# A change to a kernel

A Trainium2 kernel in raw Bass. Each change is traced through the code before it is run; then its result is given, and at the end why.

## The inputs

From the reference program:

~~~python
D_MODEL = 1024
BATCH = 1
SEQ = 256
DEPTH = 2
GRID_W = 64
N_HEADS = 8
KV_HEADS = 2
HEAD_DIM = 64
Q_PER_KV = N_HEADS // KV_HEADS
AXIS_DIM = HEAD_DIM // 2
ROPE_THETA = 10000.0
Q_BLOCK = 128
Q_DIM = N_HEADS * HEAD_DIM
KV_DIM = KV_HEADS * HEAD_DIM
CONV_CH = D_MODEL // 2
CONV_WIDTH = 31
IN_PROJ_DIM = Q_DIM + 2 * KV_DIM + 2 * CONV_CH
MIX_DIM = Q_DIM + CONV_CH
POOL_WINDOWS = (2, 4, 8, 16)
POOL_GROUPS = len(POOL_WINDOWS)
POOL_GC = D_MODEL // POOL_GROUPS
FFN_DIM = 2816
N_EXPERTS = 8
TOP_K = 2
EXPERT_DIM = 3584
PLE_DIM = 256
EPS = 1e-6
kernel_name = "hybrid_attn_conv_pool_moe_encoder"
_drawn_inputs = setup_inputs
def setup_inputs(seed: int = 0) -> dict:
    key = jax.random.key(seed)
    ks = iter(jax.random.split(key, 40))
    n_even = (DEPTH + 1) // 2
    n_odd = DEPTH // 2
    f32 = jnp.float32
    def nrm(shape, scale):
        return jax.random.normal(next(ks), shape, f32) * scale
    def gain(shape):
        return 1.0 + 0.05 * jax.random.normal(next(ks), shape, f32)
    return {
        "x": nrm((BATCH, SEQ, D_MODEL), 1.0),
        "p": nrm((DEPTH, BATCH, SEQ, PLE_DIM), 1.0),
        "norm_mix": gain((DEPTH, D_MODEL)),
        "norm_ffn": gain((DEPTH, D_MODEL)),
        "w_in": nrm((n_even, D_MODEL, IN_PROJ_DIM), D_MODEL ** -0.5),
        "q_norm": gain((n_even, HEAD_DIM)),
        "k_norm": gain((n_even, HEAD_DIM)),
        "conv_w": nrm((n_even, CONV_WIDTH, CONV_CH), CONV_WIDTH ** -0.5),
        "conv_b": nrm((n_even, CONV_CH), 0.02),
        "conv_ln_g": gain((n_even, CONV_CH)),
        "conv_ln_b": nrm((n_even, CONV_CH), 0.02),
        "w_out": nrm((n_even, MIX_DIM, D_MODEL), MIX_DIM ** -0.5),
        "ffn_wg": nrm((n_even, D_MODEL, FFN_DIM), D_MODEL ** -0.5),
        "ffn_wu": nrm((n_even, D_MODEL, FFN_DIM), D_MODEL ** -0.5),
        "ffn_wd": nrm((n_even, FFN_DIM, D_MODEL), FFN_DIM ** -0.5),
        "pool_w": nrm((n_odd, POOL_GROUPS, POOL_GC, POOL_GC), POOL_GC ** -0.5),
        "pool_scale": gain((n_odd, D_MODEL)),
        "router_w": nrm((n_odd, D_MODEL, N_EXPERTS), D_MODEL ** -0.5),
        "moe_wg": nrm((n_odd, N_EXPERTS, D_MODEL, EXPERT_DIM), D_MODEL ** -0.5),
        "moe_wu": nrm((n_odd, N_EXPERTS, D_MODEL, EXPERT_DIM), D_MODEL ** -0.5),
        "moe_wd": nrm((n_odd, N_EXPERTS, EXPERT_DIM, D_MODEL), EXPERT_DIM ** -0.5),
        "ple_norm": gain((DEPTH, D_MODEL)),
        "ple_gate_w": nrm((DEPTH, D_MODEL, D_MODEL), D_MODEL ** -0.5),
        "ple_proj": nrm((DEPTH, PLE_DIM, D_MODEL), PLE_DIM ** -0.5),
    }
def setup_inputs(seed=0):
    import zlib
    import numpy as np
    out = dict(_drawn_inputs(seed))
    spreads = {}
    factors = {'q_norm': 5.538, 'k_norm': 8.0, 'conv_b': 2.82, 'conv_ln_b': 3.522, 'ple_norm': 2.721}
    for name, (base, spread) in spreads.items():
        noise = np.random.default_rng([zlib.crc32(name.encode()), seed]).standard_normal(out[name].shape)
        drawn = base * np.exp(spread * noise) if base else spread * noise
        out[name] = __import__('jax').numpy.asarray(drawn.astype(out[name].dtype))
    for name, factor in factors.items():
        out[name] = (out[name] * factor).astype(out[name].dtype)
    return out
~~~

## The kernel

This version passes the check below. Parts that the changes do not touch are left out, as marked.

~~~python
import concourse.bass as bass
import numpy as np
from concourse import mybir
F32 = mybir.dt.float32
F32R = mybir.dt.float32r
I32 = mybir.dt.int32
U32 = mybir.dt.uint32
ALU = mybir.AluOpType
ACT = mybir.ActivationFunctionType
AX = mybir.AxisListType
P = 128
D = 1024
SEQ = 256
T = SEQ // P
KT = D // P
GRID_W = 64
HEADS, KV_HEADS, HEAD_DIM = 8, 2, 64
HALF = HEAD_DIM // 2
QK = (HEADS + KV_HEADS) * HEAD_DIM
CONV_CH, CONV_W = 512, 31
CT = CONV_CH // P
PAD = CONV_W // 2
# ... lines 23 to 28 left out
ROWS = 4
PIECE = 1024
CHUNK = 4 * PIECE
RING = 7
AHEAD = 4
FREE_AFTER = 4
NOWHERE = -1000.0
C_IDENT, C_IOTA, C_MEAN, C_ONES, C_BEFORE, C_COS, C_SIN, C_END = 0, 128, 256, 384, 512, 640, 704, 768
V_GAINS, V_CONV_W = 0, 6 * KT
V_CONV_B = V_CONV_W + CT * CONV_W
# ... lines 39 to 45 stand in the diff
        n = 4 if (j + 1) * COLS <= FFN else 2
        if j < groups:
            out += [("ffn_wg", "col", j, n), ("ffn_wu", "col", j, n)]
        if j >= 1:
            n = 4 if j * COLS <= FFN else 2
# ... lines 51 to 57 left out
        if j < groups:
            out += [("moe_wg", j), ("moe_wu", j)]
        if j >= 1:
            out.append(("moe_wd", j - 1))
    return out
# ... lines 63 to 71 stand in the diff
XP = 4 * NX
ITERS = 2 * NE
FIRST = [sum(c[3] for c in DENSE[:n]) for n in range(ND + 1)]
PB = FIRST[ND]
PT = PB + ITERS * XP
# ... lines 77 to 82 left out
    before = [m for m in range(n) if slot_of(m) == slot_of(n)]
    return FIRST[before[-1] + 1] if before else None
XSLOT = [slot_of(ND + i) for i in range(NX)]
# ... lines 86 to 88 left out
def kernel_program(nc, a, out):
    def sb(name, shape, dt=F32):
        return nc.alloc_sbuf_tensor(name, shape, dt)
    def sem(name):
        return nc.alloc_semaphore(name)
# ... lines 94 to 98 left out
    mT_hi = sb("mT_hi", [P, KT, SEQ], F32R)
    mT_lo = sb("mT_lo", [P, KT, SEQ], F32R)
    h = sb("h", [P, T, D])
    tok = sb("tok", [P, T, D])
    misc = sb("misc", [P, 2304])
# ... lines 104 to 106 left out
    conv_w = vec[:, V_CONV_W:V_CONV_B].rearrange("p (c w) -> p c w", c=CT)
    conv_b, ln_g, ln_b = vec[:, V_CONV_B:V_LN_G], vec[:, V_LN_G:V_LN_B], vec[:, V_LN_B:V_ROUTER]
# ... lines 109 to 111 left out
    rstd = sb("rstd", [P, 6, T])
    eps = sb("eps", [P, 1])
    s_small = sb("s_small", [P, 64])
# ... lines 115 to 121 left out
    ident = cst[:, C_IDENT:C_IOTA]
    iota = cst[:, C_IOTA:C_MEAN]
    mean_mat = cst[:, C_MEAN:C_ONES]
    ones_mat = cst[:, C_ONES:C_BEFORE]
    before_mat = cst[:, C_BEFORE:C_COS]
    cos = cst[:, C_COS:C_SIN].rearrange("p (t f) -> p t f", t=T)
    sin = cst[:, C_SIN:C_END].rearrange("p (t f) -> p t f", t=T)
    scratch = ring[:, FREE_AFTER:RING, :].rearrange("p s n -> p (s n)")
    taken = [0]
    def carve(n):
        taken[0] += n
        assert taken[0] <= (RING - FREE_AFTER) * CHUNK
        return scratch[:, taken[0] - n:taken[0]]
    qk = carve(T * QK).rearrange("p (t n) -> p t n", t=T)
    qk_gain = carve(QK)
# ... lines 137 to 142 stand in the diff
    probT = carve(2 * 512).rearrange("p (b k n) -> p b k n", b=2, k=T)
    upad = carve(CT * (SEQ + 2 * PAD)).rearrange("p (c n) -> p c n", c=CT)
    conv = carve(CT * SEQ).rearrange("p (c n) -> p c n", c=CT)
    sq = rope4[:, 0:T * QK].rearrange("p (t n) -> p t n", t=T)
    rope = rope4.rearrange("p (t q n f) -> p t q n f", t=T, q=4, f=HALF)
    sig_b = scratch[:, taken[0] - CT * SEQ - CT * (SEQ + 2 * PAD) - 1024:
# ... lines 149 to 158 stand in the diff
    scale_row = misc[:, 0:D]
    x_act = misc[:, 0:512]
    y_sb = misc[:, 512:1536]
    pick = misc[:, 1536:1792].rearrange("p (t n) -> p t n", t=T)
    pick_gated = misc[:, 1792:2048].rearrange("p (t n) -> p t n", t=T)
    spread = misc[:, 2048:2304]
    Y = nc.alloc_psum_tensor("Y", [P, 4, 512], F32)
    G = nc.alloc_psum_tensor("G", [P, 4, 512], F32)
    G8 = G[:, :, :].rearrange("p b (k n) -> p (b k) n", k=2)
# ... lines 168 to 171 left out
    slot_in = [sem(f"slot_in{i}") for i in range(RING)]
    hi_done, lo_done, pe_piece = sem("hi_done"), sem("lo_done"), sem("pe_piece")
    small_in, p_in, band_in, scale_in = sem("small_in"), sem("p_in"), sem("band_in"), sem("scale_in")
    x_in = [sem(f"x_in{t}") for t in range(T)]
    eps_set = sem("eps_set")
    h_ready = sem("h_ready")
    warm = sem("warm")
    ss_done, std_done, rstd_done, tok_done = sem("ss_done"), sem("std_done"), sem("rstd_done"), sem("tok_done")
    tr_done, nhi_done, nlo_done = sem("tr_done"), sem("nhi_done"), sem("nlo_done")
    qkv_copied, qk_ss, qk_std, qk_rot = sem("qkv_copied"), sem("qk_ss"), sem("qk_std"), sem("qk_rot")
    qk_tr, qk_tr_copied = sem("qk_tr"), sem("qk_tr_copied")
    sig_done, glu_done, pads_set = sem("sig_done"), sem("glu_done"), sem("pads_set")
    conv_v, diag_a, diag_p, conv_mm_a, conv_mm_p, conv_out = sem("conv_v"), sem("diag_a"), sem("diag_p"), sem("conv_mm_a"), sem("conv_mm_p"), sem("conv_out")
    sc_done, neg_done, exp_done, nrm_done = sem("sc_done"), sem("neg_done"), sem("exp_done"), sem("nrm_done")
# ... lines 186 to 191 stand in the diff
    rw_hi_done, rw_lo_done, logit_mm, route_v, gap_exp = sem("rw_hi_done"), sem("rw_lo_done"), sem("logit_mm"), sem("route_v"), sem("gap_exp")
    mask_done, rank_mm, tabs_done = sem("mask_done"), sem("rank_mm"), sem("tabs_done")
    pick_done = sem("pick_done")
    gath_mm, xhi_done, xlo_done = sem("gath_mm"), sem("xhi_done"), sem("xlo_done")
    xsilu, xmul = sem("xsilu"), sem("xmul")
    at_mm, at_hi, at_lo = sem("at_mm"), sem("at_hi"), sem("at_lo")
    y_out, sp_mm, sp_out, scat_mm, scat_add = sem("y_out"), sem("sp_mm"), sem("sp_out"), sem("scat_mm"), sem("scat_add")
    last_mm, tail_in = sem("last_mm"), sem("tail_in")
    chain_v, chain_a, chain_p = sem("chain_v"), sem("chain_a"), sem("chain_p")
    stored = sem("stored")
    w_in = a["w_in"][0].rearrange("(k p) n -> p k n", p=P)
    def dense_source(name, kind, j, pieces):
# ... lines 204 to 213 left out
        rows = m[j * ROWS * P:(j * ROWS + pieces) * P, :]
# ... lines 215 to 225 left out
    def _(sp):
        def load(n_slot, src, rows, width):
            dst = ring[:, n_slot, 0:rows * width].rearrange("p (r n) -> p r n", r=rows)
            sp.dma_start(dst, src).then_inc(slot_in[n_slot], 16)
        for t in range(T):
            sp.dma_start(h[:, t, :], a["x"][0, t * P:(t + 1) * P, :]).then_inc(x_in[t], 16)
        for n, chunk in enumerate(DENSE):
# ... lines 233 to 239 stand in the diff
            with sp.Fori(first, last) as it:
                for i, (name, j) in enumerate(EXPERT):
                    before = PB + 4 * (i - RING + 1) if i >= RING else FIRST[ND - RING + i + 1]
                    sp.wait_ge(lo_done, it * XP + before)
                    load(XSLOT[i], *moe_source(name, j, it - base))
        def tail_load(m):
            k0 = sum(TAIL_GATE[:m])
            off = 2 * PIECE if m == 0 else 0
            dst = ring[:, XSLOT[m], off:off + TAIL_GATE[m] * PIECE].rearrange("p (r n) -> p r n", n=D)
# ... lines 249 to 253 left out
            sp.wait_ge(tail_in, 16)
            load(XSLOT[0], a["ple_proj"][1].rearrange("(r p) n -> p r n", p=P), 2, D)
        expert_loads(0, NE, 0)
        sp.wait_ge(tabs_done, 1)
        n_most = sp.value_load(most[0:1, 0:1])
        with sp.If(n_most > P):
            expert_loads(NE, ITERS, NE)
            sp.wait_ge(lo_done, PT + 4 * (1 - RING))
            tail_load(0)
        with sp.Else():
            sp.wait_ge(lo_done, PB + NE * XP + 4 * (1 - RING))
            tail_load(0)
            for s in range(RING):
                i0 = XSLOT.index(s)
                sp.wait_ge(slot_in[s], 16 * (XFILL[i0] - 1 + PER * NE + (s == XSLOT[0])))
                sp.sem_inc(slot_in[s], 16 * PER * NE)
            sp.nop()
        for m in (1, 2):
            sp.wait_ge(lo_done, PT + 4 * (m - RING + 1))
# ... lines 273 to 278 left out
    def _(act):
        small = [(cst[:, :], a["consts"]), (vec[:, :], a["vectors"]),
                 (qk_gain, a["qk_gain"].broadcast_to([P, QK]))]
        for dst, src in small:
            act.dma_start(dst, src).then_inc(small_in, 16)
        n_small = 16 * 3
        def hi(n, chunk_sem=None, value=None, where=None):
            if chunk_sem is not None:
                act.wait_ge(chunk_sem, value)
            act.activation(hi_ring[:, n % AHEAD, :], where, ACT.Copy).then_inc(hi_done, 1)
        did = [0]
        def hi_upto(last):
            while did[0] <= min(last, PB - 1):
                n = did[0]
                c = max(m for m in range(ND) if FIRST[m] <= n)
                s = slot_of(c)
                if n >= AHEAD:
                    act.wait_ge(pe_piece, n - AHEAD + 1)
                off = (n - FIRST[c]) * PIECE
                hi(n, slot_in[s], 16 * fills_of(c), ring[:, s, off:off + PIECE])
                did[0] += 1
            for q in range(max(did[0] - PB, 0), last - PB + 1):
                act.wait_ge(pe_piece, PB + q - AHEAD + 1)
                hi(PB + q, slot_in[XSLOT[0]], 16 * XFILL[0], ring[:, XSLOT[0], q * PIECE:(q + 1) * PIECE])
                did[0] += 1
        def norm(i):
            act.activation(std[:, i, 0:1], eps[:, 0:1], ACT.Sqrt).then_inc(warm, 1)
            act.wait_ge(warm, i + 1)
            for t in range(T):
                act.wait_ge(h_ready, T * i + t + 1) if i else act.wait_ge(x_in[t], 16)
                act.activation(tok[:, t, :], h[:, t, :], ACT.Square, accum_out=ss[:, i, t:t + 1]).then_inc(ss_done, 1)
            act.wait_ge(ss_done, T * (i + 1))
            act.activation(std[:, i, :], ss[:, i, :], ACT.Sqrt, bias=eps[:, 0:1], scale=1.0 / D).then_inc(std_done, 1)
        def norm_hi(i, bank=G8):
            for k in range(KT):
                act.wait_ge(tr_done, KT * i + (k | 1) + 1)
                act.activation(xT_hi[:, k, :], bank[:, k, :], ACT.Copy, scale=gains[:, i, k:k + 1]).then_inc(nhi_done, 1)
        act.wait_ge(eps_set, 1)
        norm(0)
# ... lines 318 to 345 stand in the diff
                    act.activation(prob[:, i % 2, t, :], Y[:, i % 2, t * SEQ:(t + 1) * SEQ], ACT.Exp,
                                   bias=s_small[:, 44 + 2 * (i % 2) + t:45 + 2 * (i % 2) + t], scale=HEAD_DIM ** -0.5,
                                   accum_out=s_small[:, 48 + 2 * (i % 2) + t:49 + 2 * (i % 2) + t]).then_inc(exp_done, 1)
            if 1 <= i <= HEADS:
                act.wait_ge(pt_done, i)
                act.activation(probT[:, (i - 1) % 2, :, :],
                               Y[:, 2 + (i - 1) % 2, :].rearrange("p (k n) -> p k n", k=2), ACT.Copy).then_inc(pt_copied, 1)
            if i >= 3 and i % 2 == 1:
                c = (i - 3) // 2
                act.wait_ge(o_done, c + 1)
                act.activation(mT_hi[:, c, :], G[:, c % 2, 0:SEQ], ACT.Copy).then_inc(o_hi, 1)
        for c, done in ((2, conv_mm_p), (3, conv_mm_a)):
            act.wait_ge(done, CONV_W)
# ... lines 359 to 375 stand in the diff
        last_group = max(c[2] for c in DENSE if c[0] == "ffn_wg")
        act.dma_start(p_tok[0], a["p"][0, 0].rearrange("(t p) n -> p t n", p=P)).then_inc(p_in, 16)
        for n in range(6, ND):
            name, _, j, pieces = DENSE[n]
            if not name.startswith("ffn"):
                continue
            if (name, j) == ("ffn_wd", last_group):
                p_high(0)
# ... lines 384 to 393 stand in the diff
                act.activation(mT_hi[:, b:b + f, :], ffn_act[:, 0:f, :], ACT.Copy).then_inc(fhi, 1)
        def gate(i, norm_i, gate_end):
            act.wait_ge(pe_piece, gate_end)
            act.wait_ge(rstd_done, norm_i + 1)
            for t in range(T):
                act.activation(tok[:, t, :], Y[:, 2 * t:2 * t + 2, :].rearrange("p b n -> p (b n)"), ACT.Sigmoid,
                               scale=rstd[:, norm_i, t:t + 1]).then_inc(sig_gate, 1)
# ... lines 401 to 410 left out
        act.dma_start(scale_row, a["pool_scale"][0:1, :].broadcast_to([P, D])).then_inc(scale_in, 16)
        hi_upto(PB - 1 + AHEAD)
        act.activation(rw_hi[:, :, :], rw, ACT.Copy).then_inc(rw_hi_done, 1)
# ... lines 414 to 417 left out
        def gathered_hi(value):
            act.wait_ge(gath_mm, value)
            for k in range(KT):
                src = (G[:, 3, :], Y[:, 2, :])[k // 4][:, (k % 4) * P:(k % 4 + 1) * P]
                act.activation(xg_hi[:, k, :], src, ACT.Copy, scale=gains[:, 4, k:k + 1]).then_inc(xhi_done, 1)
# ... lines 423 to 481 left out
    def _(dve):
        chain = [0]
        def link(ins):
            chain[0] += 1
            ins.then_inc(chain_v, 1)
            dve.wait_ge(chain_v, chain[0])
# ... lines 488 to 491 left out
        def lo_upto(last):
            while did[0] <= last:
                n = did[0]
                dve.wait_ge(hi_done, n + 1)
                if n < PB:
                    c = max(m for m in range(ND) if FIRST[m] <= n)
                    off = (n - FIRST[c]) * PIECE
                    lo(n, ring[:, slot_of(c), off:off + PIECE])
                else:
                    lo(n, ring[:, XSLOT[0], (n - PB) * PIECE:(n - PB + 1) * PIECE])
                did[0] += 1
        def factor(i):
            dve.wait_ge(std_done, i + 1)
            dve.reciprocal(rstd[:, i, :], std[:, i, :]).then_inc(rstd_done, 1)
        def norm(i):
            factor(i)
            dve.wait_ge(rstd_done, i + 1)
            for t in range(T):
                dve.tensor_scalar(tok[:, t, :], h[:, t, :], rstd[:, i, t:t + 1], None, ALU.mult).then_inc(tok_done, 1)
        def norm_lo(i, bank=G8):
            for k in range(KT):
                dve.wait_ge(nhi_done, KT * i + (k | 1) + 1)
                dve.scalar_tensor_tensor(out=xT_lo[:, k, :], in0=bank[:, k, :], scalar=gains[:, i, k:k + 1],
                                         in1=xT_hi[:, k, :].bitcast(F32), op0=ALU.mult, op1=ALU.subtract).then_inc(nlo_done, 1)
        def add_rows(i):
            for t in range(T):
                dve.tensor_tensor(h[:, t, :], h[:, t, :], Y[:, 2 * t:2 * t + 2, :].rearrange("p b n -> p (b n)"),
                                  ALU.add).then_inc(h_ready, 1)
            dve.wait_ge(h_ready, T * (i + 1))
        dve.memset(eps[:, :], EPS).then_inc(eps_set, 1)
        for t in range(T):
            dve.wait_ge(x_in[t], 16)
        dve.sem_inc(h_ready, T)
# ... lines 525 to 562 stand in the diff
        dve.wait_ge(glu_done, 1)
        taps = [(k, c) for k in range(CONV_W) for c in range(2)]
        def tap(n):
            k, c = taps[n]
            if k == 0:
                dve.tensor_scalar(conv[:, c, :], upad[:, c, 0:SEQ], conv_w[:, c, 0:1], conv_b[:, c:c + 1],
                                  ALU.mult, ALU.add).then_inc(conv_v, 1)
            else:
                dve.wait_ge(conv_v, n - 1)
# ... lines 572 to 577 stand in the diff
                dve.wait_ge(sc_done, i + 1)
# ... lines 579 to 585 stand in the diff
            if i < HEADS:
                dve.wait_ge(exp_done, T * (i + 1))
                link(dve.reciprocal(s_small[:, 52 + 2 * b:54 + 2 * b], s_small[:, 48 + 2 * b:50 + 2 * b]))
                for t in range(T):
                    ins = dve.tensor_scalar(prob[:, b, t, :], prob[:, b, t, :], s_small[:, 52 + 2 * b + t:53 + 2 * b + t], None, ALU.mult)
                ins.then_inc(nrm_done, 1)
            if i >= 3 and i % 2 == 1:
                c = (i - 3) // 2
                dve.wait_ge(o_hi, c + 1)
                dve.tensor_tensor(mT_lo[:, c, :], G[:, c % 2, 0:SEQ], mT_hi[:, c, :].bitcast(F32), ALU.subtract).then_inc(o_lo, 1)
        while nt < len(taps):
            tap(nt)
# ... lines 598 to 614 stand in the diff
        last_group = max(c[2] for c in DENSE if c[0] == "ffn_wg")
        for n in range(6, ND):
            name, _, j, pieces = DENSE[n]
            if not name.startswith("ffn"):
                continue
# ... lines 620 to 625 stand in the diff
                dve.wait_ge(fsilu, j + 1)
                dve.tensor_tensor(ffn_act[:, 0:pieces, :], ffn_act[:, 0:pieces, :], G8[:, 4:4 + pieces, :], ALU.mult).then_inc(fmul, 1)
                dve.wait_ge(fhi, j + 1)
                dve.tensor_tensor(mT_lo[:, b:b + pieces, :], ffn_act[:, 0:pieces, :], mT_hi[:, b:b + pieces, :].bitcast(F32),
# ... lines 630 to 636 stand in the diff
                link(dve.tensor_tensor(tok[:, t, :], tok[:, t, :], G[:, 2 * t:2 * t + 2, :].rearrange("p b n -> p (b n)"), ALU.mult))
                ins = dve.tensor_tensor(h[:, t, :], h[:, t, :], tok[:, t, :], ALU.add)
                ins.then_inc(gated if i else h_ready, 1)
        norm_lo(2, Y8)
        lo_upto(FIRST[g0 + 1] - 1 + AHEAD)
# ... lines 642 to 644 left out
        dve.wait_ge(h_ready, T * 4)
# ... lines 646 to 649 left out
        dve.tensor_tensor(rw_lo[:, :, :], rw, rw_hi[:, :, :].bitcast(F32), ALU.subtract).then_inc(rw_lo_done, 1)
        dve.wait_ge(pe_piece, PB)
        dve.wait_ge(scale_in, 16)
        for t in range(T):
            dve.tensor_tensor(tok[:, t, :], Y[:, 2 * t:2 * t + 2, :].rearrange("p b n -> p (b n)"), scale_row, ALU.mult).then_inc(scaled, 1)
        dve.wait_ge(scaled, T)
        for t in range(T):
            dve.tensor_tensor(h[:, t, :], h[:, t, :], tok[:, t, :], ALU.add).then_inc(h_ready, 1)
        norm_lo(4)
        factor(4)
        dve.wait_ge(rstd_done, 5)
# ... lines 661 to 706 left out
        link(dve.scalar_tensor_tensor(out=rank1, in0=ranks, scalar=-NOWHERE, in1=mask, op0=ALU.add, op1=ALU.mult))
# ... lines 708 to 784 left out
        factor(5)
        tail_upto(9)
        gate(1)
    @block.gpsimd
    def _(pool):
# ... lines 790 to 800 stand in the diff
        pool.memset(tok[:, :, :], 0.0).then_inc(scat_add, 1)
    @block.tensor
    def _(pe):
        def piece(n, last):
            last.then_inc(pe_piece, 1)
# ... lines 806 to 809 left out
        def norm(i, bank=G8):
            src = h if i in RAW else tok
            if bank is Y8:
                pe.wait_ge(h_ready, T * (i + 1))
            for t in range(T):
                if i in RAW:
                    pe.wait_ge(h_ready, T * i + t + 1)
                else:
                    pe.wait_ge(tok_done, T * SCALED.index(i) + t + 1)
                for k in range(KT):
# ... lines 820 to 834 stand in the diff
                piece(n0 + s, ins)
            return ins
        def cols_channels(n0, pieces, bank0, width, i):
            per = PIECE // width
            tiles = width // P
            pe.wait_ge(nlo_done, KT * (i + 1))
            for s in range(pieces):
                pe.wait_ge(lo_done, n0 + s + 1)
                w_hi, w_lo = piece_at(hi_ring, n0 + s, width), piece_at(lo_ring, n0 + s, width)
                for r in range(per):
                    k = s * per + r
                    for f in range(tiles):
                        ins = three(G8[:, 2 * bank0 + f, :], w_hi[:, r, f * P:(f + 1) * P], w_lo[:, r, f * P:(f + 1) * P],
                                    xT_hi[:, k, :], xT_lo[:, k, :], k == 0 and f % 2 == 0, k == KT - 1)
                piece(n0 + s, ins)
            return ins
        def rows(n, s_hi, s_lo, bank, first, last):
            pe.wait_ge(lo_done, n + 1)
            w_hi, w_lo = hi_ring[:, n % AHEAD, :], lo_ring[:, n % AHEAD, :]
            for t in range(T):
                for c in range(2):
                    ins = three(bank[:, 2 * t + c, :], s_hi[:, t * P:(t + 1) * P], s_lo[:, t * P:(t + 1) * P],
                                w_hi[:, c * 512:(c + 1) * 512], w_lo[:, c * 512:(c + 1) * 512], first, last)
            piece(n, ins)
# ... lines 859 to 868 stand in the diff
            for t in range(T):
                ins = pe.transpose(Y[:, c // 2, (c % 2) * SEQ + t * P:(c % 2) * SEQ + (t + 1) * P],
                                   rot[:, t, c * P:(c + 1) * P], ident)
        ins.then_inc(qk_tr, 1)
        pe.wait_ge(qk_tr_copied, 2)
        for i in range(HEADS + 2):
            if i < HEADS:
                if i >= 2:
                    pe.wait_ge(exp_done, T * (i - 1))
                lo_p = (i % 2) * HEAD_DIM
                for t in range(T):
# ... lines 880 to 891 stand in the diff
                if hd >= 2:
                    pe.wait_ge(pt_copied, hd - 1)
                for k in range(T):
                    for t in range(T):
                        ins = pe.transpose(Y[:, 2 + hd % 2, k * SEQ + t * P:k * SEQ + (t + 1) * P],
# ... lines 897 to 909 left out
                    ins.then_inc(o_done, 1)
        pe.wait_ge(o_lo, 4)
        pe.wait_ge(conv_v, CONV_W * 2)
        pe.wait_ge(conv_out, 2)
# ... lines 914 to 929 stand in the diff
            for k in range(2):
                for t in range(T):
                    ins = pe.transpose(G8[:, 2 + k, t * P:(t + 1) * P], p_tok[i][:, t, k * P:(k + 1) * P], ident)
            ins.then_inc(ptok_tr, 1)
        last_group = max(c[2] for c in DENSE if c[0] == "ffn_wg")
        norm(1)
        for n in range(6, ND):
# ... lines 937 to 944 stand in the diff
                cols_channels(FIRST[n], pieces, 2, COLS * pieces // 4, 1)
# ... lines 946 to 951 stand in the diff
                    rows(FIRST[n] + f, mT_hi[:, b, :], mT_lo[:, b, :], Y, j == 0 and f == 0, j * COLS + (f + 1) * P == FFN)
        def ple(i, norm_i, first):
            pe.wait_ge(p_lo, i + 1)
            for k in range(2):
                rows(first + k, pT_hi[i][:, k, :], pT_lo[i][:, k, :], G, k == 0, k == 1)
            norm(norm_i, Y8)
            pe.wait_ge(nlo_done, KT * (norm_i + 1))
            for k in range(KT):
                rows(first + 2 + k, xT_hi[:, k, :], xT_lo[:, k, :], Y, k == 0, k == KT - 1)
        ple(0, 2, FIRST[[n for n in range(ND) if DENSE[n][0] == "proj0"][0]])
        pe.wait_ge(tok_done, T * 3)
        pe.wait_ge(band_in, 16)
        for k in range(KT):
            for t in range(T):
                ins = pe.matmul(G8[:, k, :], tok[:, t, k * P:(k + 1) * P], bands[:, t, k // 2, :], start=(t == 0), stop=(t == T - 1))
            ins.then_inc(tr_done, 1)
        for s in range(2):
            n = FIRST[ND - 1] + s
            pe.wait_ge(lo_done, n + 1)
            w_hi, w_lo = piece_at(hi_ring, n, 256), piece_at(lo_ring, n, 256)
            for r in range(4):
                g, k = 2 * s + r // 2, 4 * s + r
                pe.wait_ge(nlo_done, KT * 3 + k + 1)
# ... lines 975 to 979 left out
        pe.wait_ge(nlo_done, KT * 5)
# ... lines 981 to 992 left out
        pe.matmul(Y[:, 2, 0:NE], ones_mat, mask[:, 1, :], start=False, stop=True).then_inc(rank_mm, 1)
        def gather():
            for k in range(KT):
                dst = (G[:, 3, :], Y[:, 2, :])[k // 4][:, (k % 4) * P:(k % 4 + 1) * P]
# ... lines 997 to 1079 left out
def host_constants():
# ... lines 1081 to 1088 left out
    row, col = (pos // GRID_W).astype(np.float32), (pos % GRID_W).astype(np.float32)
# ... lines 1090 to 1126 left out
~~~

## The check

Each version is built for the chip and then run in the instruction-level simulator with its race detector on. The run must end, and the outputs must be finite and agree with the reference within bounds. A version can fail by a data race, a semaphore race, a deadlock, NaN or inf, wrong values, a read of memory that it has not written, or a refusal by the build. The simulator fills memory that was never written with NaN and refuses most reads of bytes that still belong to an earlier tile. The race detector takes semaphore waits and drains, with what follows from them, as order. Queue order serves between TensorE's matmuls and transposes, except in the row-tile case below; on another engine it does not order a compute instruction's write after an earlier compute instruction's read, whatever the distance. It also counts as data races, when nothing orders them, two engines on one PSUM bank and 32-partition quadrant, reads included; two matmuls from different row tiles of one tiling mode into one bank and quadrant; and two Pool instructions in which different Q7 cores both read or both write the same 16 partitions, the cores being counted from each operand's start partition. A wait on an engine's compute instruction covers its earlier compute instructions. Most reads of SBUF or PSUM bytes last written under another tensor's name are refused, padding included.

## Change 1, to the kernel above

~~~diff
--- before.py
+++ after.py
@@ -39,7 +39,7 @@
 V_LN_G, V_LN_B, V_ROUTER = V_CONV_B + CT, V_CONV_B + 2 * CT, V_CONV_B + 3 * CT
 V_END = V_ROUTER + KT * NE
 def dense_chunks():
-    out = [("w_in", "col", 0, 4), ("w_in", "kv", 0, 2), ("w_in", "a", 0, 4), ("w_in", "b", 0, 4),
+    out = [("w_in", "a", 0, 4), ("w_in", "b", 0, 4), ("w_in", "col", 0, 4), ("w_in", "kv", 0, 2),
            ("w_out", "row", 0, 4), ("w_out", "row", 1, 4)]
     groups = -(-FFN // COLS)
     for j in range(groups + 1):
@@ -63,9 +63,9 @@
 DENSE = dense_chunks()
 EXPERT = expert_chunks()
 TAIL_GATE = (2, 4, 2)
-RAW = (2, 4, 5)
-SCALED = (0, 1, 3)
-TAPS_PE = CONV_W
+RAW = (1, 2, 4, 5)
+SCALED = (0, 3)
+EARLY = 16
 DIAGS = 6
 ND, NX = len(DENSE), len(EXPERT)
 GROUPS = EF // COLS
@@ -137,6 +137,7 @@
     rope4 = carve(T * 4 * QK // 2)
     rot = carve(T * 768).rearrange("p (t n) -> p t n", t=T)
     v_sb = carve(T * P).rearrange("p (t n) -> p t n", t=T)
+    diag_early = scratch[:, taken[0]:taken[0] + 12 * P].rearrange("p (n c) -> p n c", c=P)
     qT = carve(4 * SEQ).rearrange("p (c n) -> p c n", c=4)
     kT = carve(2 * SEQ).rearrange("p (c n) -> p c n", c=2)
     prob = carve(2 * 512).rearrange("p (b t n) -> p b t n", b=2, t=T)
@@ -149,10 +150,16 @@
                     taken[0] - CT * SEQ - CT * (SEQ + 2 * PAD)].rearrange("p (c n) -> p c n", c=CT)
     ln_sq = rope4[:, 0:CT * SEQ].rearrange("p (c n) -> p c n", c=CT)
     ln_out = rope4[:, CT * SEQ:2 * CT * SEQ].rearrange("p (c n) -> p c n", c=CT)
-    diag = rot.rearrange("p t (n c) -> p (t n) c", c=P)
+    diag_late = rot.rearrange("p t (n c) -> p (t n) c", c=P)
+    def diag_of(c, k):
+        return (diag_early if k < EARLY else diag_late)[:, (c - 2) * DIAGS + k % DIAGS, :]
+    def diag_used(k):
+        return k - DIAGS + 1 if k < EARLY or k >= EARLY + DIAGS else 0
     ln_std = prob[:, 0, 0, :]
     ln_rstd = prob[:, 0, 1, :]
     ffn_act = misc[:, 0:1024].rearrange("p (f n) -> p f n", f=4)
+    factor_diag = misc[:, 1536:1792].rearrange("p (t n) -> p t n", t=T)
+    factor_row = misc[:, 1792:2048]
     p_tok = [misc[:, at:at + 512].rearrange("p (t n) -> p t n", t=T) for at in (1024, 0)]
     pT_hi, pT_lo = [mT_hi[:, 0:2, :], mT_hi[:, 4:6, :]], [mT_lo[:, 0:2, :], mT_lo[:, 4:6, :]]
     bands = misc[:, 0:2048].rearrange("p (t g n) -> p t g n", t=T, g=4)
@@ -186,6 +193,7 @@
     pt_done, pt_copied, o_done, o_hi, o_lo = sem("pt_done"), sem("pt_copied"), sem("o_done"), sem("o_hi"), sem("o_lo")
     mean_mm, cent_done, sq_done, var_mm = sem("mean_mm"), sem("cent_done"), sem("sq_done"), sem("var_mm")
     lnstd_done, lnn_done, silu_c, c_hi, c_lo = sem("lnstd_done"), sem("lnn_done"), sem("silu_c"), sem("c_hi"), sem("c_lo")
+    factor_d, factor_mm, factor_out, fscaled = sem("factor_d"), sem("factor_mm"), sem("factor_out"), sem("fscaled")
     fsilu, fmul, fhi, flo = sem("fsilu"), sem("fmul"), sem("fhi"), sem("flo")
     ptok_tr, p_hi, p_lo, sig_gate, gated = sem("ptok_tr"), sem("p_hi"), sem("p_lo"), sem("sig_gate"), sem("gated")
     scaled = sem("scaled")
@@ -233,7 +241,7 @@
             if last_piece_before(n) is not None:
                 sp.wait_ge(lo_done, last_piece_before(n))
             if n == 2 * FREE_AFTER:
-                sp.wait_ge(c_lo, 1)
+                sp.wait_ge(c_lo, 4)
                 sp.wait_ge(o_lo, 4)
             load(slot_of(n), *dense_source(*chunk))
         def expert_loads(first, last, base):
@@ -318,28 +326,31 @@
         hi_upto(AHEAD - 1)
         act.wait_ge(small_in, n_small)
         norm_hi(0)
-        hi_upto(5 + AHEAD)
-        act.wait_ge(pe_piece, 4)
+        hi_upto(7 + AHEAD)
+        act.wait_ge(pe_piece, 8)
+        act.activation(sig_b, G8[:, 4:8, :], ACT.Sigmoid).then_inc(sig_done, 1)
+        def diagonals(first, last):
+            for k in range(first, min(last, CONV_W)):
+                if diag_used(k) > 0:
+                    act.wait_ge(conv_mm_a, diag_used(k))
+                act.activation(diag_of(3, k), ident, ACT.Copy, scale=conv_w[:, 3, k:k + 1]).then_inc(diag_a, 1)
+        diagonals(0, DIAGS)
+        hi_upto(11 + AHEAD)
+        act.wait_ge(pe_piece, 12)
         act.activation(qk[:, :, 0:512], Y[:, 0:2, :], ACT.Copy).then_inc(qkv_copied, 1)
-        act.wait_ge(pe_piece, 6)
+        hi_upto(13 + AHEAD)
+        act.wait_ge(pe_piece, 14)
         act.activation(qk[:, :, 512:QK], Y[:, 2:4, 0:128], ACT.Copy).then_inc(qkv_copied, 1)
         act.activation(v_sb[:, :, :], Y[:, 2:4, 128:256], ACT.Copy).then_inc(qkv_copied, 1)
-        hi_upto(6 + AHEAD)
+        diagonals(DIAGS, DIAGS + 4)
         act.wait_ge(qk_ss, 1)
         act.activation(s_small[:, 20:40], s_small[:, 0:20], ACT.Sqrt, bias=eps[:, 0:1], scale=1.0 / HEAD_DIM).then_inc(qk_std, 1)
-        hi_upto(13 + AHEAD)
-        act.wait_ge(pe_piece, 14)
-        act.activation(sig_b, G8[:, 4:8, :], ACT.Sigmoid).then_inc(sig_done, 1)
+        diagonals(DIAGS + 4, EARLY)
         act.wait_ge(qk_tr, 1)
         act.activation(qT[:, :, :], Y[:, 0:2, :].rearrange("p b (k n) -> p (b k) n", k=2), ACT.Copy).then_inc(qk_tr_copied, 1)
         act.activation(kT[:, :, :], Y[:, 2, :].rearrange("p (k n) -> p k n", k=2), ACT.Copy).then_inc(qk_tr_copied, 1)
-        def diagonals(first, last):
-            for k in range(first, min(last, CONV_W)):
-                if k >= DIAGS:
-                    act.wait_ge(conv_mm_a, k - DIAGS + 1)
-                act.activation(diag[:, k % DIAGS, :], ident, ACT.Copy, scale=conv_w[:, 3, k:k + 1]).then_inc(diag_a, 1)
         for i in range(HEADS + 2):
-            diagonals(4 * i, 4 * i + 4)
+            diagonals(EARLY + 2 * i, EARLY + 2 * i + 2)
             if i < HEADS:
                 act.wait_ge(neg_done, i + 1)
                 for t in range(T):
@@ -359,17 +370,23 @@
             act.activation(conv[:, c, :], G[:, c, 0:SEQ], ACT.Identity, bias=conv_b[:, c:c + 1]).then_inc(conv_out, 1)
         act.wait_ge(cent_done, 1)
         act.activation(ln_sq, conv, ACT.Square).then_inc(sq_done, 1)
-        hi_upto(15 + AHEAD)
+        hi_upto(14 + AHEAD)
         act.wait_ge(var_mm, 1)
         act.activation(ln_std, G[:, 1, 0:SEQ], ACT.Sqrt, bias=eps[:, 0:1]).then_inc(lnstd_done, 1)
         act.wait_ge(lnn_done, 1)
-        for c in range(CT):
-            act.activation(ln_out[:, c, :], conv[:, c, :], ACT.Silu, bias=ln_b[:, c:c + 1], scale=ln_g[:, c:c + 1]).then_inc(silu_c, 1)
-        act.wait_ge(silu_c, CT)
-        act.activation(mT_hi[:, 4:8, :], ln_out, ACT.Copy).then_inc(c_hi, 1)
+        for c in range(CT + 1):
+            if c < CT:
+                act.activation(ln_out[:, c, :], conv[:, c, :], ACT.Silu, bias=ln_b[:, c:c + 1], scale=ln_g[:, c:c + 1]).then_inc(silu_c, 1)
+            if c:
+                act.wait_ge(silu_c, c)
+                act.activation(mT_hi[:, 3 + c, :], ln_out[:, c - 1, :], ACT.Copy).then_inc(c_hi, 1)
+                hi_upto(13 + c + AHEAD)
         hi_upto(21 + AHEAD)
+        norm_hi(1)
         norm(1)
-        norm_hi(1)
+        hi_upto(FIRST[7] - 1 + AHEAD)
+        act.wait_ge(factor_mm, 1)
+        act.activation(factor_row, Y[:, 0, 0:SEQ], ACT.Copy).then_inc(factor_out, 1)
         def p_high(i):
             act.wait_ge(ptok_tr, i + 1)
             act.activation(pT_hi[i], G8[:, 2:4, :], ACT.Copy).then_inc(p_hi, 1)
@@ -384,10 +401,8 @@
             hi_upto(FIRST[n + 1] - 1 + AHEAD)
             f = pieces if name != "ffn_wd" else 0
             if name == "ffn_wg":
-                act.wait_ge(pe_piece, FIRST[n + 1])
-                if j >= 1:
-                    act.wait_ge(flo, j)
-                act.activation(ffn_act[:, 0:f, :], G8[:, 0:f, :], ACT.Silu).then_inc(fsilu, 1)
+                act.wait_ge(fscaled, j + 1)
+                act.activation(ffn_act[:, 0:f, :], ffn_act[:, 0:f, :], ACT.Silu).then_inc(fsilu, 1)
             if name == "ffn_wu":
                 act.wait_ge(fmul, j + 1)
                 b = 4 * (j % 2)
@@ -525,38 +540,7 @@
         norm(0)
         lo_upto(AHEAD - 1)
         norm_lo(0)
-        lo_upto(5 + AHEAD)
-        dve.wait_ge(qkv_copied, 2)
-        qkh = qk.rearrange("p t (n f) -> p (t n) f", f=HEAD_DIM)
-        link(dve.tensor_tensor(sq, qk, qk, ALU.mult))
-        dve.tensor_reduce(s_small[:, 0:20], sq.rearrange("p t (n f) -> p (t n) f", f=HEAD_DIM), AX.X, ALU.add).then_inc(qk_ss, 1)
-        lo_upto(6 + AHEAD)
-        dve.wait_ge(qk_std, 1)
-        link(dve.reciprocal(s_small[:, 0:20], s_small[:, 20:40]))
-        link(dve.tensor_tensor(qkh, qkh, s_small[:, 0:20].unsqueeze(2).broadcast_to([P, 20, HEAD_DIM]), ALU.mult))
-        for t in range(T):
-            ins = dve.tensor_tensor(qk[:, t, :], qk[:, t, :], qk_gain, ALU.mult)
-        link(ins)
-        for t in range(T):
-            x = qk[:, t, :].rearrange("p (n c f) -> p n c f", c=2, f=HALF)
-            cb = cos[:, t, :].unsqueeze(1).broadcast_to([P, 10, HALF])
-            sn = sin[:, t, :].unsqueeze(1).broadcast_to([P, 10, HALF])
-            r = rope[:, t]
-            dve.tensor_tensor(r[:, 0], x[:, :, 0, :], cb, ALU.mult)
-            dve.tensor_tensor(r[:, 1], x[:, :, 1, :], sn, ALU.mult)
-            dve.tensor_tensor(r[:, 2], x[:, :, 1, :], cb, ALU.mult)
-            ins = dve.tensor_tensor(r[:, 3], x[:, :, 0, :], sn, ALU.mult)
-        link(ins)
-        for t in range(T):
-            r = rope[:, t]
-            q_out = rot[:, t, 0:512].rearrange("p (n c f) -> p n c f", c=2, f=HALF)
-            k_out = rot[:, t, 512:768].rearrange("p (n u c f) -> p n u c f", u=2, c=2, f=HALF)
-            for c, (m, op) in enumerate(((0, ALU.subtract), (2, ALU.add))):
-                ins = dve.tensor_tensor(q_out[:, :, c, :], r[:, m, 0:8, :], r[:, m + 1, 0:8, :], op)
-                for u in range(2):
-                    ins = dve.tensor_tensor(k_out[:, :, u, c, :], r[:, m, 8:10, :], r[:, m + 1, 8:10, :], op)
-        ins.then_inc(qk_rot, 1)
-        lo_upto(13 + AHEAD)
+        lo_upto(7 + AHEAD)
         dve.wait_ge(pads_set, 1)
         dve.wait_ge(sig_done, 1)
         dve.tensor_tensor(upad[:, :, PAD:PAD + SEQ], G8[:, 0:4, :], sig_b, ALU.mult).then_inc(glu_done, 1)
@@ -572,6 +556,40 @@
                 dve.scalar_tensor_tensor(out=conv[:, c, :], in0=upad[:, c, k:k + SEQ], scalar=conv_w[:, c, k:k + 1],
                                          in1=conv[:, c, :], op0=ALU.mult, op1=ALU.add).then_inc(conv_v, 1)
         nt = 0
+        for n in range(8, 14):
+            for _ in range(5):
+                tap(nt)
+                nt += 1
+            lo_upto(n + AHEAD)
+        dve.wait_ge(qkv_copied, 2)
+        qkh = qk.rearrange("p t (n f) -> p (t n) f", f=HEAD_DIM)
+        link(dve.tensor_tensor(sq, qk, qk, ALU.mult))
+        dve.tensor_reduce(s_small[:, 0:20], sq.rearrange("p t (n f) -> p (t n) f", f=HEAD_DIM), AX.X, ALU.add).then_inc(qk_ss, 1)
+        dve.wait_ge(qk_std, 1)
+        link(dve.reciprocal(s_small[:, 0:20], s_small[:, 20:40]))
+        link(dve.tensor_tensor(qkh, qkh, s_small[:, 0:20].unsqueeze(2).broadcast_to([P, 20, HEAD_DIM]), ALU.mult))
+        for t in range(T):
+            ins = dve.tensor_tensor(qk[:, t, :], qk[:, t, :], qk_gain, ALU.mult)
+        link(ins)
+        for t in range(T):
+            x = qk[:, t, :].rearrange("p (n c f) -> p n c f", c=2, f=HALF)
+            cb = cos[:, t, :].unsqueeze(1).broadcast_to([P, 10, HALF])
+            sn = sin[:, t, :].unsqueeze(1).broadcast_to([P, 10, HALF])
+            r = rope[:, t]
+            dve.tensor_tensor(r[:, 0], x[:, :, 0, :], cb, ALU.mult)
+            dve.tensor_tensor(r[:, 1], x[:, :, 1, :], sn, ALU.mult)
+            dve.tensor_tensor(r[:, 2], x[:, :, 1, :], cb, ALU.mult)
+            ins = dve.tensor_tensor(r[:, 3], x[:, :, 0, :], sn, ALU.mult)
+        link(ins)
+        for t in range(T):
+            r = rope[:, t]
+            q_out = rot[:, t, 0:512].rearrange("p (n c f) -> p n c f", c=2, f=HALF)
+            k_out = rot[:, t, 512:768].rearrange("p (n u c f) -> p n u c f", u=2, c=2, f=HALF)
+            for c, (m, op) in enumerate(((0, ALU.subtract), (2, ALU.add))):
+                ins = dve.tensor_tensor(q_out[:, :, c, :], r[:, m, 0:8, :], r[:, m + 1, 0:8, :], op)
+                for u in range(2):
+                    ins = dve.tensor_tensor(k_out[:, :, u, c, :], r[:, m, 8:10, :], r[:, m + 1, 8:10, :], op)
+        ins.then_inc(qk_rot, 1)
         for i in range(HEADS + 2):
             if i < HEADS:
                 b = i % 2
@@ -579,7 +597,7 @@
                 link(dve.tensor_reduce(s_small[:, 40 + 2 * b:42 + 2 * b], Y[:, b, :].rearrange("p (t n) -> p t n", t=T), AX.X, ALU.max))
                 dve.tensor_scalar(s_small[:, 44 + 2 * b:46 + 2 * b], s_small[:, 40 + 2 * b:42 + 2 * b], -HEAD_DIM ** -0.5,
                                   None, ALU.mult).then_inc(neg_done, 1)
-            for _ in range(7):
+            for _ in range(4):
                 if nt < len(taps):
                     tap(nt)
                     nt += 1
@@ -598,17 +616,22 @@
             nt += 1
         dve.wait_ge(mean_mm, 1)
         dve.tensor_tensor(conv, conv, G[:, 0, 0:SEQ].unsqueeze(1).broadcast_to([P, CT, SEQ]), ALU.subtract).then_inc(cent_done, 1)
-        lo_upto(15 + AHEAD)
+        lo_upto(14 + AHEAD)
         dve.wait_ge(lnstd_done, 1)
         link(dve.reciprocal(ln_rstd, ln_std))
         dve.tensor_tensor(conv, conv, ln_rstd.unsqueeze(1).broadcast_to([P, CT, SEQ]), ALU.mult).then_inc(lnn_done, 1)
-        dve.wait_ge(c_hi, 1)
-        dve.tensor_tensor(mT_lo[:, 4:8, :], ln_out, mT_hi[:, 4:8, :].bitcast(F32), ALU.subtract).then_inc(c_lo, 1)
+        for c in range(CT):
+            dve.wait_ge(c_hi, c + 1)
+            dve.tensor_tensor(mT_lo[:, 4 + c, :], ln_out[:, c, :], mT_hi[:, 4 + c, :].bitcast(F32), ALU.subtract).then_inc(c_lo, 1)
+            lo_upto(14 + c + AHEAD)
         lo_upto(21 + AHEAD)
         dve.wait_ge(pe_piece, 22)
         add_rows(1)
-        norm(1)
         norm_lo(1)
+        factor(1)
+        dve.wait_ge(rstd_done, 2)
+        for t in range(T):
+            dve.tensor_scalar(factor_diag[:, t, :], ident, rstd[:, 1, t:t + 1], None, ALU.mult).then_inc(factor_d, 1)
         def p_low(i):
             dve.wait_ge(p_hi, i + 1)
             dve.tensor_tensor(pT_lo[i], G8[:, 2:4, :], pT_hi[i].bitcast(F32), ALU.subtract).then_inc(p_lo, 1)
@@ -620,6 +643,13 @@
             if (name, j) == ("ffn_wd", last_group):
                 p_low(0)
             lo_upto(FIRST[n + 1] - 1 + AHEAD)
+            if name == "ffn_wg":
+                if j:
+                    dve.wait_ge(flo, j)
+                dve.wait_ge(factor_out, 1)
+                dve.wait_ge(pe_piece, FIRST[n + 1])
+                dve.tensor_tensor(ffn_act[:, 0:pieces, :], G8[:, 0:pieces, :],
+                                  factor_row.unsqueeze(1).broadcast_to([P, pieces, SEQ]), ALU.mult).then_inc(fscaled, 1)
             if name == "ffn_wu":
                 b = 4 * (j % 2)
                 dve.wait_ge(pe_piece, FIRST[n + 1])
@@ -630,7 +660,10 @@
                                   ALU.subtract).then_inc(flo, 1)
         g0 = [n for n in range(ND) if DENSE[n][0] == "proj0"][0]
         dve.wait_ge(pe_piece, FIRST[g0])
-        add_rows(2)
+        for t in range(T):
+            dve.scalar_tensor_tensor(out=h[:, t, :], in0=Y[:, 2 * t:2 * t + 2, :].rearrange("p b n -> p (b n)"),
+                                     scalar=rstd[:, 1, t:t + 1], in1=h[:, t, :], op0=ALU.mult, op1=ALU.add).then_inc(h_ready, 1)
+        dve.wait_ge(h_ready, T * 3)
         def gate(i):
             for t in range(T):
                 dve.wait_ge(sig_gate, T * i + t + 1)
@@ -790,11 +823,12 @@
         pool.memset(upad[:, :, 0:PAD], 0.0)
         pool.memset(upad[:, :, PAD + SEQ:], 0.0).then_inc(pads_set, 1)
         pool.wait_ge(small_in, 16 * 3)
-        pool.wait_ge(qk_tr, 1)
         for k in range(CONV_W):
-            if k >= DIAGS:
-                pool.wait_ge(conv_mm_p, k - DIAGS + 1)
-            pool.tensor_scalar(diag[:, DIAGS + k % DIAGS, :], ident, conv_w[:, 2, k:k + 1], None, ALU.mult).then_inc(diag_p, 1)
+            if k == EARLY:
+                pool.wait_ge(qk_tr, 1)
+            if diag_used(k) > 0:
+                pool.wait_ge(conv_mm_p, diag_used(k))
+            pool.tensor_scalar(diag_of(2, k), ident, conv_w[:, 2, k:k + 1], None, ALU.mult).then_inc(diag_p, 1)
         pool.wait_ge(tabs_done, 1)
         pool.memset(y_sb, 0.0).then_inc(y_out, 1)
         pool.memset(spread, 0.0).then_inc(sp_out, 1)
@@ -820,15 +854,13 @@
                     ins = pe.transpose(bank[:, k, t * P:(t + 1) * P], src[:, t, k * P:(k + 1) * P], ident)
                     if t == T - 1:
                         ins.then_inc(tr_done, 1)
-        def cols_tokens(n0, pieces, dst, width, i, wait_k):
+        def cols_tokens(n0, pieces, dst, width):
             per = PIECE // width
             for s in range(pieces):
                 pe.wait_ge(lo_done, n0 + s + 1)
                 w_hi, w_lo = piece_at(hi_ring, n0 + s, width), piece_at(lo_ring, n0 + s, width)
                 for r in range(per):
                     k = s * per + r
-                    if wait_k:
-                        pe.wait_ge(nlo_done, KT * i + k + 1)
                     for t in range(T):
                         ins = three(dst(t), xT_hi[:, k, t * P:(t + 1) * P], xT_lo[:, k, t * P:(t + 1) * P],
                                     w_hi[:, r, :], w_lo[:, r, :], k == 0, k == KT - 1)
@@ -859,10 +891,18 @@
             return ins
         pe.wait_ge(small_in, 16 * 3)
         norm(0)
-        cols_tokens(0, 4, lambda t: Y[:, t, :], 512, 0, True)
-        cols_tokens(4, 2, lambda t: Y[:, 2 + t, 0:256], 256, 0, False)
-        cols_channels(6, 4, 0, 512, 0)
-        cols_channels(10, 4, 2, 512, 0)
+        cols_channels(0, 4, 0, 512, 0)
+        cols_channels(4, 4, 2, 512, 0)
+        cols_tokens(8, 4, lambda t: Y[:, t, :], 512)
+        cols_tokens(12, 2, lambda t: Y[:, 2 + t, 0:256], 256)
+        def conv_taps(first, last):
+            for k in range(first, min(last, CONV_W)):
+                for c, made, done in ((2, diag_p, conv_mm_p), (3, diag_a, conv_mm_a)):
+                    pe.wait_ge(made, k + 1)
+                    pe.matmul(G[:, c, 0:SEQ], diag_of(c, k), upad[:, c, k:k + SEQ],
+                              start=(k == 0), stop=(k == CONV_W - 1)).then_inc(done, 1)
+        pe.wait_ge(glu_done, 1)
+        conv_taps(0, EARLY)
         pe.wait_ge(qk_rot, 1)
         pe.wait_ge(qkv_copied, 3)
         for c in range(6):
@@ -880,12 +920,7 @@
                     ins = pe.matmul(Y[:, i % 2, t * SEQ:(t + 1) * SEQ], qT[lo_p:lo_p + HEAD_DIM, i // 2, t * P:(t + 1) * P],
                                     kT[lo_p:lo_p + HEAD_DIM, i // 4, :], start=True, stop=True)
                 ins.then_inc(sc_done, 1)
-            pe.wait_ge(glu_done, 1)
-            for k in range(4 * i, min(4 * i + 4, CONV_W)):
-                for c, made, done in ((2, diag_p, conv_mm_p), (3, diag_a, conv_mm_a)):
-                    pe.wait_ge(made, k + 1)
-                    pe.matmul(G[:, c, 0:SEQ], diag[:, (DIAGS if c == 2 else 0) + k % DIAGS, :], upad[:, c, k:k + SEQ],
-                              start=(k == 0), stop=(k == CONV_W - 1)).then_inc(done, 1)
+            conv_taps(EARLY + 2 * i, EARLY + 2 * i + 2)
             if 1 <= i <= HEADS:
                 hd = i - 1
                 pe.wait_ge(nrm_done, hd + 1)
@@ -914,16 +949,15 @@
         for c in range(CT):
             ins = pe.matmul(G[:, 0, 0:SEQ], mean_mat, conv[:, c, :], start=(c == 0), stop=(c == CT - 1))
         ins.then_inc(mean_mm, 1)
-        for e in range(2):
-            rows(14 + e, mT_hi[:, e, :], mT_lo[:, e, :], Y, e == 0, False)
+        rows(14, mT_hi[:, 0, :], mT_lo[:, 0, :], Y, True, False)
         pe.wait_ge(sq_done, 1)
         for c in range(CT):
             ins = pe.matmul(G[:, 1, 0:SEQ], mean_mat, ln_sq[:, c, :], start=(c == 0), stop=(c == CT - 1))
         ins.then_inc(var_mm, 1)
-        for e in range(2, 4):
+        for e in range(1, 4):
             rows(14 + e, mT_hi[:, e, :], mT_lo[:, e, :], Y, False, False)
-        pe.wait_ge(c_lo, 1)
         for e in range(4, 8):
+            pe.wait_ge(c_lo, e - 3)
             rows(14 + e, mT_hi[:, e, :], mT_lo[:, e, :], Y, False, e == 7)
         def p_transposes(i):
             pe.wait_ge(p_in, 16 * (i + 1))
@@ -937,8 +971,13 @@
             name, _, j, pieces = DENSE[n]
             if name == "ffn_wg":
                 if j >= 1:
-                    pe.wait_ge(fsilu, j)
+                    pe.wait_ge(fscaled, j)
                 cols_channels(FIRST[n], pieces, 0, COLS * pieces // 4, 1)
+                if j == 0:
+                    pe.wait_ge(factor_d, T)
+                    for t in range(T):
+                        ins = pe.matmul(Y[:, 0, t * P:(t + 1) * P], ones_mat, factor_diag[:, t, :], start=True, stop=True)
+                    ins.then_inc(factor_mm, 1)
             if name == "ffn_wu":
                 if j >= 1:
                     pe.wait_ge(fmul, j)
@@ -946,6 +985,7 @@
             if name == "ffn_wd":
                 if j == last_group:
                     p_transposes(0)
+                pe.wait_ge(factor_out, 1)
                 pe.wait_ge(flo, j + 1)
                 for f in range(pieces):
                     b = 4 * (j % 2) + f
~~~

### Trace

1. Hunks in order.
- `dense_chunks`: w_in order becomes a, b, col, kv, so FIRST is 0, 4, 8, 12, 14, 18, 22.
- `RAW`, `SCALED`: norm 1 moves from scaled to raw. `EARLY = 16` replaces `TAPS_PE`.
- `diag_early`: 12*P words at the start of qT/kT. `diag_late` is rot. `diag_of`, `diag_used`, `factor_diag` (misc 1536:1792) and `factor_row` (misc 1792:2048) are new.
- Semaphores factor_d, factor_mm, factor_out, fscaled. SP waits c_lo 4.
- ACT: sigmoid earlier, diagonals split, c_hi per channel tile, norm_hi(1) before norm(1), factor_row copy, silu from SBUF.
- DVE: glu first, 30 taps before rope, 4 per head after, c_lo per tile, `norm(1)` replaced by norm_lo, factor and factor_diag. It also scales gate products into ffn_act and multiplies the final add by rstd.
- Pool: early diagonals before qk_tr.
- PE: channels first, taps 0 to 15 before the transposes, rows and c_lo split, factor matmul into Y bank 0, fscaled and factor_out waits.

2. Does diag_early clobber live data? It holds 1536 words; qT is 1024 and kT 512, an exact overlay. ACT writes qT after `act.wait_ge(qk_tr, 1)`. PE issues `conv_taps(0, EARLY)` before the transposes that raise qk_tr, so the wait covers those reads. PE's diag_p waits order the Pool writes as well. rot has 2*768 = 1536 words; ACT and Pool both pass qk_tr before k = 16 overwrites it. This overlay holds.

3. Slot reuse. k=6 uses slot 0 and waits for count 1. k=15 uses slot 3 and waits for 10. k=16 to 21 fill late slots 4,5,0,1,2,3 with no previous diagonal. k=22 reuses slot 4 and waits for 17, the completion of k=16. k=30 waits for 25. Correct for both engines.

4. PSUM in the projection. cols_channels(0) writes G banks 0 and 1 after `nlo_done` reaches 8, and the second call writes banks 2 and 3. Sigmoid waits for pe_piece 8; glu waits for sig_done. cols_tokens uses only Y, and its dropped nlo waits are covered by the earlier wait for 8. PE waits for glu_done before taps write G banks 2 and 3. Y banks 0,1 are copied after piece 12, while PE writes banks 2,3. No shared bank is unordered.

5. Can the front stall? ACT reaches hi 11 on pe_piece 8, hi 15 on 12 and hi 17 on 14. DVE's n=8 trip takes taps 0 to 4 then lo 12; its n=13 trip ends at tap 29 and lo 17. ACT makes diagonals 6 to 9 with conv_mm_a 1 to 4, then waits for qk_ss. PE may pause at k=10, but DVE needs only qkv_copied to give qk_ss, so ACT proceeds. The reduce's read of sq is ordered before rope overwrites it by qk_ss, ACT's sqrt and qk_std. Tap n waits for n-1 completed taps, covering tap n-2 on the same channel tile. Four taps over ten trips exceed the remaining 32. This part advances.

6. Attention trip i=0 makes and uses k=16,17; i=3 uses 22,23 with 17,18 completed at the latest; i=7 uses 30. ACT makes each pair before its exp, PE after its scores. No cycle appears.

7. Convolution tail. PE gives piece 15 through `rows(14, ...)` before sq_done, so hi 18 passes. Pieces 15, 16 and 17 need no c_lo, and release hi 19, 20 and 21 in ACT's c=2, 3 and 4 trips. DVE lo 19 follows c_hi 2; lo 21 follows c_hi 4. PE e=4 needs c_lo 1 and e=7 needs 4. SP's wait for 4 covers the last ln_out read.

8. Norm 1. h_ready has T from sem_inc and two more from `add_rows(1)`; PE waits for 3 and 4 and transposes h. tr_done and nhi_done reach 16. ACT writes squares to tok and gives std_done 2. The DVE call `norm(1)` is gone, and with it two tok_done increments; factor(1) raises only rstd_done. Which waits count tok_done must be followed through the later norms.

9. Factor path. factor_d reaches 2, matching `pe.wait_ge(factor_d, T)`. The ones matmul writes columns 0:128 and 128:256 of Y bank 0; the second start clears bits but not data, and neither result accumulates. Per the Trainium skill's PSUM page, that preserves the first half. h_ready ordered the earlier Y readers. ACT copies it to factor_row, and wd's first Y write waits for factor_out. factor_row and factor_diag do not overlap ffn_act or p_tok[0]. The unseen band-load wait cannot be checked for its later reuse.

10. FFN. For j=0 DVE waits for piece 26 and factor_out, writes ffn_act and raises fscaled; ACT then applies silu, and DVE multiplies by G8[4:]. For j=1 it also needs flo 1, already raised by wu 0. For j=5 only G8[0:2] is read, so p_transposes into bank 1 do not meet it; fscaled 5 was awaited before. The scalar on each up projection is postponed to the final per-token `scalar_tensor_tensor`, which is algebraically equal since wd is linear. It has one PSUM tensor and raises h_ready to 6. PE can therefore reach ple(0).

11. Return to tok_done. PE's norm uses the adjusted index only for i in SCALED: norm(0) waits for 1 and 2. After ple(0), the printed and unchanged line is `pe.wait_ge(tok_done, T * 3)`, that is 6. Who can raise it? `dve.norm` gives T per call. The original sequence was norms 0, 1 and 3, totals 2, 4 and 6. Now norm(0) gives 2, norm(1) is removed, and norm 3 brings 4. The call in lines 646-649 is left out, but `SCALED = (0, 3)` and the original threshold fit exactly one norm there.

12. Consequence: tok_done stops at 4 and PE never passes 6. The band matmuls and their tr_done are not issued; ACT norm_hi(3) and DVE norm_lo(3) await them, so pool pieces do not finish and `dve.wait_ge(pe_piece, PB)` cannot pass. Nothing printed downstream can raise tok_done first.

13. Ranking: overlays, banks and values before this point close on printed waits, apart from the unseen band-load wait. The missing two increments are independent of schedule and meet an absolute threshold. The forecast is a hang at PE's tok_done wait before the band matmuls; the residual doubt is an unseen extra tok_done increment.

Verdict before the run: it deadlocks (chance of passing: 4 in 100).

### Result

The version deadlocked.

~~~text
DeadlockException: Deadlock detected!
simulate(): machine quiescent with 27 timeline(s) still parked — deadlock:
  core 0 I-2588: parked on SemWait { wait: SyncWait { sync_type: semaphore, id: 124, ant_name: Some("nhi_done"), wait_mode: sem_ge_imm, wait_value: Some(26), wait_reg: None }, receive_overhead_ns: 7 }
[cut]
~~~

## Trying a fix

Steps 8, 11 and 12 found it. The message's I-2588 awaits `nhi_done` 26, which is 8 * 3 + 2, the first wait of `norm_lo(3)`; behind it PE likely stays at `pe.wait_ge(tok_done, T * 3)`, with 4 of the 6 increments available since norm 1 left `SCALED`.

~~~diff
--- before.py
+++ after.py
@@ -1000,5 +1000,5 @@
                 rows(first + 2 + k, xT_hi[:, k, :], xT_lo[:, k, :], Y, k == 0, k == KT - 1)
         ple(0, 2, FIRST[[n for n in range(ND) if DENSE[n][0] == "proj0"][0]])
-        pe.wait_ge(tok_done, T * 3)
+        pe.wait_ge(tok_done, T * len(SCALED))
         pe.wait_ge(band_in, 16)
         for k in range(KT):
~~~

The wait becomes 4: two increments from norm 0 and, likely in the left-out lines, two from norm 3. It still covers both tiles that the band matmuls read, so `tr_done` and then `nhi_done` can pass. The printed ACT waits on `factor_mm` and `fscaled` precede the likely ACT band load over `factor_diag` and `factor_row`. A late race or another unseen absolute count is the remaining risk, and a modest one. Chance of passing: 87 in 100.

The patched version passed the check.

The run confirms that a wait of 4 is reachable and that nothing behind it fails the check; the patched version was not run on a chip. The patch cures the fault: the wait still covers both norm 3 tiles that the band matmuls read, adds no order and gives up no part of the change. That norm 3 supplies the last two increments, and that ACT issues the band load, rested on left-out lines.

## Why change 1 failed

A wait for at least an absolute count can pass only if its producers can reach that count without anything that lies behind the wait, and the count must be high enough to cover the increments that the reader needs. The code sets the rule: each DVE `norm` call raises `tok_done` T times, while `norm_lo` and `factor` never do. Before the change, `SCALED = (0, 1, 3)` held three norms, so `T * 3` matched. A chip would hang as well: the Trainium skill's page on debugging hangs lists unsatisfiable semaphore waits as a cause.

The trace in hindsight. Steps 11 and 12 decided it and hold. Step 1 is loose where it says that `norm(1)` is replaced by norm_lo, since `norm_lo(1)` already stood there and only the factor lines are new. Step 11 inferred one norm 3 call in left-out lines from the old threshold; the message and the pass of the patched version support that. The doubt in step 13 about an unseen extra increment is settled: the failing version hung, so none made up the count. The doubt in step 9 about the band load over factor_row and factor_diag is settled for the simulator only, by the same pass, with which the closings of steps 2 to 10 are also consistent.

To carry over. When a change adds or drops increments of a semaphore, recount every absolute threshold on it, including waits outside the helper that the change adjusts; here that was the wait in the band code, which did not index by `SCALED`.
